# A change to a kernel

A Trainium2 kernel in Tile. Each change is traced through the code before it is run; then its result is given, and at the end why.

## The inputs

From the reference program:

~~~python
D_MODEL = 1024
BATCH = 1
SEQ = 1024
DEPTH = 2
CTX_LEN = 256
GRID_W = 64
EPS = 1e-6
SSD_HEADS = 16
SSD_HEAD_DIM = 64
SSD_WIDTH = SSD_HEADS * SSD_HEAD_DIM
SSD_GROUPS = 2
SSD_STATE = 128
SSD_CONV = 5
SSD_CHUNK = 128
SSD_XBC = SSD_WIDTH + 2 * SSD_GROUPS * SSD_STATE
DT_MIN = 0.001
DT_MAX = 0.1
ATT_HEADS = 8
ATT_KV_HEADS = 2
ATT_HEAD_DIM = 64
ATT_WIDTH = ATT_HEADS * ATT_HEAD_DIM
ATT_KV_WIDTH = ATT_KV_HEADS * ATT_HEAD_DIM
WINDOW = 128
ATT_BLOCK = 128
ROPE_BASE = 10000.0
CONV_WIDTH = 512
CONV_KERNEL = 31
MIX_WIDTH = SSD_WIDTH + ATT_WIDTH + CONV_WIDTH
IN_SIZES = (SSD_XBC, SSD_WIDTH, 2 * SSD_HEADS, ATT_WIDTH, ATT_KV_WIDTH, ATT_KV_WIDTH, ATT_WIDTH, 2 * CONV_WIDTH, CONV_WIDTH)
IN_WIDTH = sum(IN_SIZES)
kernel_name = 'hybrid_ssd_swa_conformer_prefix_block'
_drawn_inputs = setup_inputs
def setup_inputs(seed: int = 0) -> dict:
    key = jax.random.key(seed)
    ks = jax.random.split(key, 24)
    f32 = jnp.float32
    def nrm(k, shape, s):
        return jax.random.normal(k, shape, f32) * s
    u = jax.random.uniform(ks[10], (DEPTH, 2, SSD_HEADS), f32)
    dt0 = jnp.exp(u * (math.log(DT_MAX) - math.log(DT_MIN)) + math.log(DT_MIN))
    return {
        'x': nrm(ks[0], (BATCH, SEQ, D_MODEL), 1.0),
        'c': nrm(ks[1], (BATCH, D_MODEL), 1.0),
        'ctx': nrm(ks[2], (BATCH, CTX_LEN, D_MODEL), 1.0),
        'c_ctx': nrm(ks[3], (D_MODEL,), 1.0),
        'w_mod': nrm(ks[4], (DEPTH, D_MODEL, 3 * D_MODEL), 0.5 * D_MODEL ** -0.5),
        'b_mod': nrm(ks[5], (DEPTH, 3 * D_MODEL), 0.02),
        'norm_w': 1.0 + nrm(ks[6], (DEPTH, D_MODEL), 0.02),
        'w_in': nrm(ks[7], (DEPTH, D_MODEL, IN_WIDTH), D_MODEL ** -0.5),
        'ssd_conv_w': nrm(ks[8], (DEPTH, SSD_CONV, SSD_XBC), SSD_CONV ** -0.5),
        'ssd_conv_b': nrm(ks[9], (DEPTH, SSD_XBC), 0.02),
        'ssd_dt_bias': dt0 + jnp.log(-jnp.expm1(-dt0)),
        'ssd_a_log': jnp.log(jax.random.uniform(ks[11], (DEPTH, 2, SSD_HEADS), f32, 1.0, 16.0)),
        'ssd_d': 1.0 + nrm(ks[12], (DEPTH, SSD_HEADS), 0.1),
        'ssd_norm_w': 1.0 + nrm(ks[13], (DEPTH, SSD_WIDTH), 0.02),
        'attn_sink': nrm(ks[14], (DEPTH, ATT_HEADS), 0.5),
        'conv_dw_w': nrm(ks[15], (DEPTH, CONV_KERNEL, CONV_WIDTH), CONV_KERNEL ** -0.5),
        'conv_dw_b': nrm(ks[16], (DEPTH, CONV_WIDTH), 0.02),
        'conv_ln_w': 1.0 + nrm(ks[17], (DEPTH, CONV_WIDTH), 0.02),
        'conv_ln_b': nrm(ks[18], (DEPTH, CONV_WIDTH), 0.02),
        'conv_pw_w': nrm(ks[19], (DEPTH, CONV_WIDTH, CONV_WIDTH), CONV_WIDTH ** -0.5),
        'conv_pw_b': nrm(ks[20], (DEPTH, CONV_WIDTH), 0.02),
        'w_out': nrm(ks[21], (DEPTH, MIX_WIDTH, D_MODEL), MIX_WIDTH ** -0.5),
        'final_norm_w': 1.0 + nrm(ks[22], (D_MODEL,), 0.02),
    }
def setup_inputs(seed=0):
    import zlib
    import numpy as np
    out = dict(_drawn_inputs(seed))
    spreads = {}
    factors = {'ctx': 4.62,
     'norm_w': 6.397,
     'ssd_conv_b': 6.573,
     'ssd_d': 5.122,
     'ssd_norm_w': 8.0,
     'attn_sink': 8.0,
     'conv_dw_b': 8.0,
     'conv_ln_w': 8.0,
     'conv_ln_b': 8.0,
     'conv_pw_b': 8.0,
     'final_norm_w': 2.815}
    for name, (base, spread) in spreads.items():
        noise = np.random.default_rng([zlib.crc32(name.encode()), seed]).standard_normal(out[name].shape)
        drawn = base * np.exp(spread * noise) if base else spread * noise
        out[name] = jnp.asarray(drawn.astype(out[name].dtype))
    for name, factor in factors.items():
        out[name] = (out[name] * factor).astype(out[name].dtype)
    return out
~~~

## The kernel

This version passes the check below. Parts that the changes do not touch are left out, as marked.

~~~python
from contextlib import ExitStack
import numpy as np
import concourse.bass as bass
import concourse.tile as tile
from concourse import mybir
from concourse.masks import make_identity
F32 = mybir.dt.float32
F32R = mybir.dt.float32r
BF16 = mybir.dt.bfloat16
I32 = mybir.dt.int32
AF = mybir.ActivationFunctionType
ALU = mybir.AluOpType
PSUM = bass.MemoryType.PSUM
DRAM = bass.MemoryType.DRAM
P = 128
DEPTH = 2
SEQ = 1024
CTX = 256
T = SEQ + CTX
NCH = T // P
D = 1024
KD = D // P
EPS = 1e-6
NEG = -3.0e38
C_X, C_B, C_C, C_Z, C_DT = 0, 1024, 1280, 1536, 2560
C_Q, C_K, C_V, C_AG = 2592, 3104, 3232, 3360
C_VAL, C_GT, C_CG = 3872, 4384, 4896
CTXB = (0, 256)
LATB = ((256, 512), (768, 512))
ALLB = (CTXB,) + LATB
R_BMOD, R_NW, R_CW, R_CB, R_SNW, R_DWB, R_LNW, R_LNB, R_PWB = 0, 24, 32, 92, 104, 112, 116, 120, 124
TCARGS = dict(schedule_with_timeline_sim=True)
RA = 1340
NW = 4
NR = 4
NRA = 3
AHEAD = 4000
WAHEAD = 1500
HEAD = 300
SEP = (4, 2, 2, 2, 9)
def build(tc, A, out, stop=None, dbg=None):
# ... lines 42 to 44 left out
    def pool(name, bufs=1, space=None, stack=es, side=None):
        kw = {}
        if space is not None:
            kw["space"] = space
        if space is not DRAM:
            kw["reuse_waits"] = "tile"
        if side is not None:
            kw["side"] = side
        return stack.enter_context(tc.tile_pool(name=name, bufs=bufs, **kw))
# ... lines 54 to 58 left out
    def f32(ap):
        return ap.bitcast(F32)
    def f32r(ap):
        return ap.bitcast(F32R)
    def mm(o, l, r, start=True, stop=True):
        nc.tensor.matmul(o, l, r, start=start, stop=stop)
    def flat(ap):
        return ap.rearrange("p a b -> p (a b)")
    ident = cp.tile([P, P], F32, name="ident")
    make_identity(nc, ident)
    identb = cp.tile([P, P], BF16, name="identb")
    nc.vector.tensor_copy(out=identb, in_=ident)
    ones = cp.tile([P, P], F32, name="ones")
    nc.gpsimd.memset(ones, 1.0)
    triu = cp.tile([P, P], F32, name="triu")
    nc.gpsimd.affine_select(out=triu, in_=ones, compare_op=ALU.is_ge, fill=0.0, base=0, pattern=[[1, P]], channel_multiplier=-1)
    tril = cp.tile([P, P], F32, name="tril")
    nc.gpsimd.affine_select(out=tril, in_=ones, compare_op=ALU.is_ge, fill=0.0, base=0, pattern=[[-1, P]], channel_multiplier=1)
    mask_lt = cp.tile([P, P], BF16, name="mask_lt")
    mask_gt = cp.tile([P, P], BF16, name="mask_gt")
    nc.vector.tensor_scalar(out=mask_lt, in0=triu, scalar1=-1.0, scalar2=-NEG, op0=ALU.add, op1=ALU.mult)
    nc.vector.tensor_scalar(out=mask_gt, in0=tril, scalar1=-1.0, scalar2=-NEG, op0=ALU.add, op1=ALU.mult)
    sel_c = cp.tile([P, 16], BF16, name="sel_c")
    sel_f = cp.tile([P, 16], F32, name="sel_f")
    nc.vector.tensor_reduce(out=sel_f, in_=ident[:, 0:96].rearrange("p (a b) -> p b a", b=16), axis=mybir.AxisListType.X, op=ALU.add)
    nc.vector.tensor_copy(out=sel_c, in_=sel_f)
    sel2 = cp.tile([P, 2], F32, name="sel2")
# ... lines 86 to 89 left out
    sc32 = cp.tile([P, KD, 32], F32, name="sc32")
    modT = [cp.tile([P, 24, 2], F32, name=f"mod{l}") for l in range(DEPTH)]
    gmod = [cp.tile([P, KD, 2], F32, name=f"gmod{l}") for l in range(DEPTH)]
    rlate = cp.tile([P, 4], F32, name="rlate")
    ystat = cp.tile([P, 2, NCH], F32, name="ystat")
    xTd = [dp.tile([P, KD, T], F32, name=f"xT{l}") for l in range(DEPTH)]
    oTd = [dp.tile([P, 16, T], F32, name=f"oT{l}") for l in range(DEPTH)]
    yTd = [dp.tile([P, KD, T], F32, name=f"yT{l}") for l in range(DEPTH)]
    csd = [dp.tile([2, 3, 2, 2, 4, T], BF16, name=f"cs{l}") for l in range(DEPTH)]
    glTd = [dp.tile([P, RA], F32, name=f"glT{l}") for l in range(DEPTH)]
    agd = [dp.tile([P, 4, T], F32, name=f"ag{l}") for l in range(DEPTH)]
    uTd = [dp.tile([P, 4, T], F32, name=f"uT{l}") for l in range(DEPTH)]
    def shift(l, d, ci):
        return modT[l][:, d, ci:ci + 1]
    def gate(l, d, ci):
        return modT[l][:, 16 + d, ci:ci + 1]
    def mod_rows(ps, get):
        for k in range(KD):
            j = k % 4
            mm(ps[32 * j:32 * j + 32, :], sc32[:, k, :], get(k), start=(k < 4), stop=(k >= 4))
    def mod_finish(l, qs, ps_list, pm):
        for q, ps in zip(qs, ps_list):
            for i in range(4):
                mm(pm[:, (q % 2 * 4 + i) * 2:(q % 2 * 4 + i) * 2 + 2], ps[:, i * P:(i + 1) * P], sel2)
        return pm
    def mod_apply(l, part, pm):
        m0 = part * 8
        nc.vector.tensor_tensor(out=modT[l][:, m0:m0 + 8, :], in0=pm[:, 0:16].rearrange("p (a b) -> p a b", b=2),
                                in1=vec1[l][:, R_BMOD + m0:R_BMOD + m0 + 8].unsqueeze(2).to_broadcast([P, 8, 2]), op=ALU.add)
        if part == 1:
            scale_vec(l)
    def scale_vec(l):
        nc.vector.scalar_tensor_tensor(out=gmod[l], in0=modT[l][:, 8:16, :], scalar=1.0,
                                       in1=vec1[l][:, R_NW:R_NW + 8].unsqueeze(2).to_broadcast([P, KD, 2]), op0=ALU.add, op1=ALU.mult)
    hcur = {}
    def h_tiles(l):
        if l not in hcur:
            hcur[l] = ([hp.tile([P, T], F32R, tag="hA", name=f"hh{d}") for d in range(KD)],
                       [hp.tile([P, T], F32R, tag="hB", name=f"hl{d}") for d in range(KD)])
        return hcur[l]
    def norm_h(l, off, n, xs, r):
        hi, lo = h_tiles(l)
        ci = 1 if off < CTX else 0
        for d in range(KD):
            h = hi[d][:, off:off + n]
            t = xs[d]
            nc.vector.scalar_tensor_tensor(out=t, in0=xs[d], scalar=gmod[l][:, d, ci:ci + 1], in1=r, op0=ALU.mult, op1=ALU.mult)
            nc.scalar.activation(out=h, in_=t, func=AF.Identity, bias=shift(l, d, ci))
            nc.vector.scalar_tensor_tensor(out=lo[d][:, off:off + n], in0=t, scalar=shift(l, d, ci), in1=f32(h), op0=ALU.add, op1=ALU.subtract)
    def rsqrt(t, ms, count):
        y, x, a, b = (t[:, i, :] for i in range(4))
        nc.vector.tensor_scalar(out=x, in0=ms, scalar1=1.0 / count, scalar2=EPS, op0=ALU.mult, op1=ALU.add)
        nc.vector.tensor_scalar(out=y.bitcast(I32), in0=x.bitcast(I32), scalar1=-0.5, scalar2=1597463007.0, op0=ALU.mult, op1=ALU.add)
        for _ in range(4):
            nc.vector.scalar_tensor_tensor(out=a, in0=y, scalar=-0.5, in1=y, op0=ALU.mult, op1=ALU.mult)
            nc.vector.tensor_tensor(out=b, in0=a, in1=x, op=ALU.mult)
            nc.vector.scalar_tensor_tensor(out=y, in0=b, scalar=1.5, in1=y, op0=ALU.add, op1=ALU.mult)
        return y
    class SumSq:
        def __init__(self, np_, n, bufs=3, width=512):
            self.np_, self.n, self.acc, self.new, self.bufs, self.width = np_, n, None, None, bufs, width
        def add(self, ap):
            sq = self.np_.tile([P, self.width], F32, tag="sq", name="sq", bufs=self.bufs)
            s = sq[:, 0:self.n]
            nc.scalar.activation(out=s, in_=ap, func=AF.Square)
            if self.acc is None:
                self.acc = s
                return
            if self.new is not None:
                nc.gpsimd.tensor_tensor(out=self.acc, in0=self.acc, in1=self.new, op=ALU.add)
            self.new = s
        def rsqrt(self, ps, count):
            nb = self.n // P
            nc.gpsimd.tensor_tensor(out=self.acc, in0=self.acc, in1=self.new, op=ALU.add)
            for i in range(nb):
                mm(ps[:, i:i + 1], self.acc[:, i * P:(i + 1) * P], ones[:, 0:1])
            t = self.np_.tile([P, 4, 4], F32, tag="nt", name="nt", bufs=2)
            return rsqrt(t[:, :, 0:nb], ps[:, 0:nb], count)
        def rows(self, ps, count, cols=None):
            r = self.rsqrt(ps if cols is None else cols, count)
            for i in range(self.n // P):
                mm(ps[:, i * P:(i + 1) * P], r[:, i:i + 1].to_broadcast([P, P]), ident)
            return ps[:, 0:self.n]
    with ExitStack() as st:
        ip = pool("init", 1, None, st)
        ipp = pool("initp", 1, PSUM, st)
        def tr():
            return ipp.tile([P, 512], F32, tag="tr", name="tr", bufs=3)
        r3 = ip.tile([16, P], F32, name="r3")
        nc.sync.dma_start(out=r3[0:8], in_=A["c"].rearrange("b (r p) -> (b r) p", p=P))
        nc.sync.dma_start(out=r3[8:16], in_=A["c_ctx"].rearrange("(r p) -> r p", p=P))
        xtok = []
        for c in range(NCH):
            t = ip.tile([P, D], F32, tag="xtok", name="xtok", bufs=14)
# ... lines 184 to 187 left out
        for part in (1, 0):
            for q in (part * 2, part * 2 + 1):
                for kk in range(4):
                    wm = ip.tile([P, 2, 512], F32, tag="wm", name="wm", bufs=7)
# ... lines 192 to 195 left out
        vec3 = ip.tile([P, 16], F32, name="vec3")
        nc.vector.tensor_copy(out=vec3, in_=pt[:, 0:16])
        nc.gpsimd.memset(sc32, 0.0)
        th = ip.tile([P, 16], F32, name="th")
# ... lines 200 to 202 left out
        def vectors(l):
            r1 = ip.tile([P, P], F32, tag="r1", name="r1", bufs=2)
# ... lines 205 to 216 left out
            r2 = ip.tile([124, P], F32, tag="r2", name="r2", bufs=2)
# ... lines 218 to 221 left out
            v1 = cp.tile([P, P], F32, name=f"vec1_{l}")
            v2 = cp.tile([P, 31, 4], F32, name=f"vec2_{l}")
# ... lines 224 to 229 left out
            for lst, nm, n in ((alog, "ssd_a_log", 32), (dtb, "ssd_dt_bias", 32), (dvec, "ssd_d", 16), (sinkv, "attn_sink", 8)):
                t = cp.tile([P, n], F32, name=f"{nm}{l}")
# ... lines 232 to 236 left out
            t = cp.tile([P, 8], F32, name=f"nsink{l}")
# ... lines 238 to 243 left out
        xraw = [hp.tile([P, T], F32, tag="hB", name=f"xr{d}") for d in range(KD)]
        hi, lo = h_tiles(0)
        ssq = ip.tile([P, NCH], F32, name="ssq")
        junk = hi[0][:, 0:D]
        xch = {}
        for off, n in ALLB:
# ... lines 250 to 252 left out
            nt = ip.tile([P, 4, 4], F32, tag="nt", name="nt", bufs=2)
# ... lines 254 to 257 left out
            else:
                rb = pj.tile([P, 512], F32, tag="pj", name="rb")
                for c in range(c0, c1):
                    mm(rb[:, (c - c0) * P:(c - c0 + 1) * P], rq[:, c - c0:c - c0 + 1].to_broadcast([P, P]), ident)
                rs = ip.tile([P, n], F32, tag=f"rs{off}", name="rs")
                nc.scalar.activation(out=rs, in_=rb[:, 0:n], func=AF.Copy)
            for d in range(KD):
# ... lines 265 to 270 left out
                if not late:
                    per = D // n
                    if d % per == 0:
                        xt = ip.tile([P, D], F32, tag="xtok", name="xch", bufs=14)
                    xx = xch[off, d] = xt[:, d % per * n:(d % per + 1) * n]
                    nc.vector.tensor_tensor(out=xx, in0=pt[:, 0:n], in1=rs, op=ALU.mult)
        for part in (1, 0):
            mrs = []
            qs = (part * 2, part * 2 + 1)
            for q in qs:
                ps = ipp.tile([P, 512], F32, tag="tm", name="tm", bufs=3)
                mod_rows(ps, lambda k: wms[q, k // 2][:, k % 2, :])
                mr = ip.tile([P, 512], F32, tag="mr", name="mr", bufs=2)
                nc.scalar.activation(out=mr, in_=ps, func=AF.Copy)
                mrs.append(mr)
            mod_apply(0, part, mod_finish(0, qs, mrs, ipp.tile([P, 512], F32, tag="tm", name="tm", bufs=3)))
        for off, n in ALLB[0:2]:
# ... lines 288 to 301 left out
    def split_unit(dmas, m=P, w=4):
        with tc.high_priority(WAHEAD):
            raw = wp.tile([P, 4, P], F32, tag="wr", name="wr", bufs=NR)
            hi = wp.tile([P, 4, P], F32R, tag="wh", name="wh")
            lo = wp.tile([P, 4, P], F32R, tag="wl", name="wl")
            dmas(raw)
            nc.scalar.activation(out=hi[:, :, 0:m], in_=raw[:, :, 0:m], func=AF.Copy)
            low_eng.reverse()
            low_eng[0].tensor_tensor(out=lo[:, :, 0:m], in0=raw[:, :, 0:m], in1=f32(hi[:, :, 0:m]), op=ALU.subtract)
        return hi, lo
    def load_w(l, cols, m=P):
        v = A["w_in"][l].rearrange("(k p) c -> p k c", p=P)
        units = []
        for u in range(2):
            def dmas(raw, u=u):
                o = 0
                for c0, w in cols:
                    nc.sync.dma_start(out=raw[:, :, o:o + w], in_=v[:, u * 4:u * 4 + 4, c0:c0 + w])
                    o += w
            units.append(split_unit(dmas, m))
        return units
# ... lines 323 to 328 left out
            def dmas(raw, u=u):
                if u == 2:
                    for g in range(2):
                        r0 = 1024 + g * 256
                        nc.sync.dma_start(out=raw[g * 64:(g + 1) * 64, :, :], in_=w[r0:r0 + 256, c].rearrange("(r p) c -> p r c", p=64))
                else:
                    nc.sync.dma_start(out=raw, in_=v[:, u * 4:u * 4 + 4, c])
            units.append(split_unit(dmas))
        return units
    def gemm1(units, rh, rl, n, m=P, order=None):
        ps = pj.tile([P, 512], F32, tag="pj", name="pj")
        o = ps[0:m, 0:n]
        ks = order or list(range(len(units) * 4))
        for k in ks:
            wh, wl = units[k // 4]
            h, w_ = rh(k), wh[:, k % 4, 0:m]
            mm(o, w_, h, start=(k == ks[0]), stop=False)
            mm(o, w_, rl(k), start=False, stop=False)
            mm(o, wl[:, k % 4, 0:m], h, start=False, stop=(k == ks[-1]))
        return o
    def gemm(l, units, blocks, use, m=P):
        hi, lo = hcur[l]
        for off, n in blocks:
            use(off, n, gemm1(units, lambda k: hi[k][:, off:off + n], lambda k: lo[k][:, off:off + n], n, m))
# ... lines 353 to 370 left out
    def conv31(l, j, u, g):
        n = u.shape[1]
        nc.scalar.activation(out=u, in_=g[:, 0:n], func=AF.Identity, scale=vec2[l][:, 0, j:j + 1], bias=vec1[l][:, R_DWB + j:R_DWB + j + 1])
        for t in range(1, 31):
            nc.vector.scalar_tensor_tensor(out=u, in0=g[:, t:t + n], scalar=vec2[l][:, t, j:j + 1], in1=u, op0=ALU.mult, op1=ALU.add)
    def hp_ops():
        res = []
        for k in range(16):
            t = hp.tile([P, T], F32R, tag="hA" if k < 8 else "hB", name="hx")
            res.append((t[:, 0:512], t[:, 512:1024]))
        return res
    class Modulation:
        def __init__(self, todo, mp):
            self.todo, self.mp, self.prev = list(todo), mp, None
        def tick(self):
            if not self.todo and self.prev is None:
                return
            ps = pj.tile([P, 512], F32, tag="pj", name="pm")
            if self.prev is not None:
                l, m, mr = self.prev
                self.prev = None
                mm(ps[:, 256:258], mr, sel2)
                nc.scalar.activation(out=modT[l][:, m, :], in_=ps[:, 256:258], func=AF.Identity, bias=vec1[l][:, R_BMOD + m:R_BMOD + m + 1])
                if m == 15:
                    scale_vec(l)
            if self.todo:
                l, m = self.todo.pop(0)
                us = []
                for u in range(2):
                    with tc.high_priority(WAHEAD):
                        t = wp.tile([P, 4, P], F32, tag="wr", name="wm", bufs=NR)
                        nc.sync.dma_start(out=t, in_=A["w_mod"][l].rearrange("(k p) c -> p k c", p=P)[:, u * 4:u * 4 + 4, m * P:(m + 1) * P])
                    us.append(t)
                for k in range(KD):
                    j = k % 4
                    mm(ps[32 * j:32 * j + 32, 0:P], sc32[:, k, :], us[k // 4][:, k % 4, :], start=(k < 4), stop=(k >= 4))
                mr = self.mp.tile([P, P], F32, tag="mr", name="mr", bufs=2)
                nc.scalar.activation(out=mr, in_=ps[:, 0:P], func=AF.Copy)
                self.prev = (l, m, mr)
    def ssd_section(l, last):
        v1 = vec1[l]
        gblocks = LATB if last else ALLB
        with ExitStack() as st:
            sp = pool(f"sd{l}", 1, None, st)
            pp = pool(f"sdp{l}", 1, PSUM, st)
            def sm():
                return pp.tile([P, 512], F32, tag="sm", name="sm", bufs=3)
            mod = Modulation([(0, m) for m in range(16, 24)] + [(1, m) for m in range(24)] if l == 0 else [], sp)
            w = load_w(l, ((C_DT, 32),), m=32)
            def use_dt(off, n, ps):
                nc.scalar.activation(out=dtr[0:32, off:off + n], in_=ps, func=AF.Copy)
            def ra(name):
                return sp.tile([P, RA], F32, tag="ra", name=name, bufs=NRA)
            def conv5_parts(col, j, dst=None):
# ... lines 425 to 430 left out
                def use(off, n, ps):
                    o = off + 2 if off < CTX else off + 6
                    nc.scalar.activation(out=raw[:, o:o + n], in_=ps, func=AF.Copy)
                    i0, o0, n = {0: (0, 0, 256), 256: (260, 256, 510), 768: (770, 766, 514)}[off]
                    acc = sp.tile([P, 516], F32, tag="ac", name="acc", bufs=2)[:, 0:n]
                    nc.scalar.activation(out=acc, in_=raw[:, i0:i0 + n], func=AF.Identity, scale=v1[:, R_CW + j:R_CW + j + 1], bias=v1[:, R_CB + j:R_CB + j + 1])
                    for t in range(1, 5):
                        cw = R_CW + 12 * t + j
                        nc.vector.scalar_tensor_tensor(out=acc, in0=raw[:, i0 + t:i0 + t + n], scalar=v1[:, cw:cw + 1], in1=acc, op0=ALU.mult, op1=ALU.add)
                    d = dst[:, o0:o0 + n]
                    nc.scalar.activation(out=d, in_=acc, func=AF.Tanh)
                    nc.vector.scalar_tensor_tensor(out=d, in0=d, scalar=1.0, in1=acc, op0=ALU.add, op1=ALU.mult)
                return dst, lambda blocks: gemm(l, w, blocks, use)
            def conv5(col, j, dst=None):
                dst, part = conv5_parts(col, j, dst)
                part(ALLB)
                mod.tick()
                return dst
            dtr = ra("dtr")
            xs = []
            for d in range(KD):
                x = sp.tile([P, 512], F32, tag="xk", name="xs", bufs=7)
# ... lines 453 to 468 left out
            def d1(name, keep=False, dt_=F32):
                if keep:
                    return sp.tile([P, NCH * 32], F32, tag=name, name=name)
                t = sp.tile([P, 512], dt_, tag="xk", name=name, bufs=7)
                return t[:, 0:NCH * 32]
            def v3(ap):
                return ap.rearrange("p (c j) -> p c j", j=32)
            def bc(t):
                return t.unsqueeze(1).to_broadcast([P, NCH, 32])
# ... lines 478 to 520 left out
            L = []
            for g in range(2):
                qq = sp.tile([P, NCH, P], BF16, tag=("cbs", "btok")[g], name="qq")
                def v4(ap):
                    return ap.rearrange("p c (d j) -> p c d j", d=2)
# ... lines 526 to 533 left out
                lt = sp.tile([P, T], BF16, tag=f"L{g}", name="L")
                for b0 in range(0, NCH, 4):
                    nb = min(4, NCH - b0)
                    pr = pp.tile([P, 1024], BF16, tag="sm", name="pr", bufs=3)
# ... lines 538 to 543 left out
            def conv_gemm(j):
# ... lines 545 to 551 left out
                for off, n in gblocks:
                    h, lw = (lambda k: hi[k][:, off:off + n]), (lambda k: lo[k][:, off:off + n])
                    sg = sp.tile([P, 512], F32, tag="sz", name="sg", bufs=3)
# ... lines 555 to 558 left out
                def taps():
                    for off, n in gblocks:
                        u0 = off if off < CTX else off + 30
                        u = sp.tile([P, 512], F32, tag="u", name="u", bufs=2)[:, 0:n]
                        conv31(l, j, u, gl[:, u0:u0 + n + 30])
                        nc.sync.dma_start(out=uTd[l][:, j, off:off + n], in_=u)
                def keep():
                    g0 = 0 if gblocks[0][0] < CTX else CTX + 30
                    nc.sync.dma_start(out=glTd[l][:, g0:], in_=gl[:, g0:])
                if j == 3:
                    return keep
                return taps
            def gate_gemm(r):
                w = load_w(l, ((C_AG + r * 64, 64), (C_AG + 256 + r * 64, 64)))
                def use(off, n, ps):
                    t = sp.tile([P, 512], F32, tag="sz", name="ag", bufs=3)[:, 0:n]
                    nc.scalar.activation(out=t, in_=ps, func=AF.Copy)
                    nc.scalar.dma_start(out=agd[l][:, r, off:off + n], in_=t)
                gemm(l, w, gblocks, use)
            groups = {}
            def bc_group(g):
                bt = conv5(C_B + g * P, 8 + g) if g else bt0
                btok = sp.tile([P, NCH, P], F32, tag="btok", name="btok")
                for b0 in range(0, NCH, 4):
                    nb = min(4, NCH - b0)
                    ps = sm()
                    for c in range(b0, b0 + nb):
                        nc.tensor.transpose(ps[:, (c - b0) * P:(c - b0 + 1) * P], bt[:, c * P:(c + 1) * P], ident)
                    nc.scalar.activation(out=flat(btok[:, b0:b0 + nb, :]), in_=ps[:, 0:nb * P], func=AF.Copy)
                ct = conv5(C_C + g * P, 10 + g, sp.tile([P, T], F32, tag="ct", name="ct"))
                cbs = sp.tile([P, NCH, P], F32, tag="cbs", name="cbs")
                for b0 in range(0, NCH, 4):
                    nb = min(4, NCH - b0)
                    ps = sm()
                    for c in range(b0, b0 + nb):
                        mm(ps[:, (c - b0) * P:(c - b0 + 1) * P], bt[:, c * P:(c + 1) * P], ct[:, c * P:(c + 1) * P])
                    nc.scalar.activation(out=flat(cbs[:, b0:b0 + nb, :]), in_=ps[:, 0:nb * P], func=AF.Copy)
                groups[g] = (btok, ct, cbs)
            def inputs(i):
                xk = [sp.tile([P, 2, 256], F32, tag="xk", name="xk", bufs=7) for _ in range(5)]
                for jj in range(2):
                    acc = conv5(C_X + (2 * i + jj) * P, 2 * i + jj)
                    for b0 in range(0, NCH, 4):
                        nb = min(4, NCH - b0)
                        ps = sm()
                        for c in range(b0, b0 + nb):
                            nc.tensor.transpose(ps[:, (c - b0) * P:(c - b0 + 1) * P], acc[:, c * P:(c + 1) * P], ident)
                        for q in range(nb // 2):
                            nc.scalar.activation(out=xk[b0 // 2 + q][:, :, jj * P:(jj + 1) * P], in_=ps[:, q * 256:(q + 1) * 256].rearrange("p (a b) -> p a b", b=P), func=AF.Copy)
                return xk
            def half(i, xk):
# ... lines 610 to 613 left out
                def sel4(t):
                    return t.rearrange("p (d h) -> p d h", d=2)[:, :, 4 * hf:4 * hf + 4]
                Rs = []
                for _ in range(2):
                    R = sp.tile([P, 2, 4, P], BF16, tag="R", name="R", bufs=2)
                    nc.vector.tensor_copy(out=R, in_=sel4(sel_c).unsqueeze(3).to_broadcast([P, 2, 4, P]))
                    Rs.append(R)
                def xc(c):
                    return xk[c // 2][:, c % 2, :].rearrange("p (h q) -> p h q", q=64)
                def hb(arr, c, d):
                    return arr[:, c, 16 * d + H0:16 * d + H0 + 4].unsqueeze(2).to_broadcast([P, 4, 64])
                def h3(ap):
                    return ap.rearrange("p (h q) -> p h q", q=64)
                yp = {}
                nv = [0]
                def diag(c):
                    R = Rs[nv[0] % 2]
# ... lines 631 to 634 left out
                    for dd in range(2):
                        pc = pp.tile([P, 4, P], F32, tag="pc", name="pc", bufs=2)
                        mm(pc, lt[0:99, c * P:(c + 1) * P], R[0:99, dd], start=True, stop=False)
                        mm(pc, identb, (mask_lt, mask_gt)[dd].unsqueeze(1).to_broadcast([P, 4, P]), start=False, stop=True)
                        e = sp.tile([P, 4, P], F32, tag="ex", name="ex", bufs=3)
# ... lines 640 to 644 left out
                def visit(c, d, yo, first):
                    if first and c // 2 not in yp:
                        yp[c // 2] = sp.tile([P, 2, 256], F32, tag="yp", name="yp", bufs=4)
# ... lines 648 to 650 left out
                    if yo is not None:
                        ye = sp.tile([P, 256], F32, tag="ye", name="ye", bufs=2)
                        nc.vector.tensor_tensor(out=h3(ye), in0=h3(yo), in1=hb(ecs3, c, d), op=ALU.mult)
                        nc.gpsimd.tensor_tensor(out=y, in0=y, in1=ye, op=ALU.add)
                    if not first:
# ... lines 656 to 661 left out
                        yT = sp.tile([P, 2, P], F32, tag="yT", name="yT", bufs=2)
                        nc.scalar.activation(out=yT, in_=ps[:, 0:256].rearrange("p (a b) -> p a b", b=P), func=AF.Copy, scale=0.5)
                        nc.scalar.dma_start(out=yTd[l][:, 2 * i:2 * i + 2, c * P:(c + 1) * P], in_=yT)
                S = None
                seen = set()
                steps = [(0, 1), (1, 0)] + [(2 + k, 9 - k) for k in range(8)]
                for si, (cf, cb) in enumerate(steps):
                    need_y = not (last and si < 2)
                    yo = None
                    if need_y and S is not None:
                        yo = pp.tile([P, 2, 256], F32, tag="yo", name="yo", bufs=1)
                        for d, c in ((0, cf), (1, cb)):
                            mm(yo[:, d, :], ct[:, c * P:(c + 1) * P], S[:, d, :])
                    if si < 9:
                        stp = sm()
                        for d, c in ((0, cf), (1, cb)):
                            xs = sp.tile([P, 256], F32, tag="xs", name="xs", bufs=2)
                            nc.gpsimd.tensor_tensor(out=h3(xs), in0=xc(c), in1=hb(ws3, c, d), op=ALU.mult)
                            mm(stp[:, d * 256:(d + 1) * 256], btok[:, c, :], xs)
                        sn = sp.tile([P, 2, 256], F32, tag="S", name="S", bufs=2)
# ... lines 682 to 687 left out
                        S = sn
# ... lines 689 to 703 left out
            for r in range(4):
                gate_gemm(r)
            while mod.todo or mod.prev:
                mod.tick()
    def att_section(l, last):
        SW = [i ^ 16 for i in range(32)]
        SG = 3
        v1 = vec1[l]
        qblocks = LATB if last else ALLB
        first = []
        with ExitStack() as st:
            sa = pool(f"ata{l}", 1, None, st)
            pp = pool(f"atp{l}", 1, PSUM, st)
            KH = [sa.tile([P, T], F32R, name=f"kh{g}") for g in range(2)]
            KL = [sa.tile([P, T], F32R, name=f"kl{g}") for g in range(2)]
            qt = sa.tile([P, 4, T], F32, name="qt")
            nident = sa.tile([P, P], BF16, name="nident")
            nc.vector.tensor_scalar_mul(out=nident, in0=identb, scalar1=-1.0)
            vtok = sa.tile([P, NCH, P], F32, name="vtok")
            with ExitStack() as st2:
                sb = pool(f"atb{l}", 2, None, st2)
                cos = sb.tile([P, SEQ], F32, name="cos", bufs=1)
                sin = sb.tile([P, SEQ], F32, name="sin", bufs=1)
                nc.sync.dma_start(out=cos, in_=A["rope_cos"])
                nc.sync.dma_start(out=sin, in_=A["rope_sin"])
                def rope(dst, off, n, ps):
                    if off < CTX:
                        nc.scalar.activation(out=dst, in_=ps, func=AF.Copy)
                        return
                    o = off - CTX
                    sh = sb.tile([P, 512], F32, tag="sh", name="sh")
                    nc.vector.stream_shuffle(out=sh[:, 0:n], in_=ps, mask=SW)
                    nc.vector.tensor_tensor(out=dst, in0=ps, in1=cos[:, o:o + n], op=ALU.mult)
                    nc.gpsimd.tensor_tensor(out=sh[:, 0:n], in0=sh[:, 0:n], in1=sin[:, o:o + n], op=ALU.mult)
                    nc.gpsimd.tensor_tensor(out=dst, in0=dst, in1=sh[:, 0:n], op=ALU.add)
                def use_k(off, n, ps):
                    kb = sb.tile([P, 512], F32, tag="kb", name="kb")
                    rope(kb[:, 0:n], off, n, ps)
                    cols = slice(off, off + n)
                    for g in range(2):
                        a, b = slice(g * 64, g * 64 + 64), slice(64 - g * 64, 128 - g * 64)
                        nc.scalar.activation(out=KH[g][a, cols], in_=kb[a, 0:n], func=AF.Copy, scale=-0.125)
                        nc.scalar.activation(out=KH[g][b, cols], in_=kb[a, 0:n], func=AF.Copy, scale=-0.125)
                        for q in (a, b):
                            nc.vector.scalar_tensor_tensor(out=KL[g][q, cols], in0=kb[a, 0:n], scalar=-0.125, in1=f32(KH[g][a, cols]), op0=ALU.mult, op1=ALU.subtract)
                gemm(l, load_w(l, ((C_K, P),)), ALLB, use_k)
                def use_v(off, n, ps):
                    vt = sb.tile([P, 512], F32, tag="kb", name="vt")
                    nc.scalar.activation(out=vt[:, 0:n], in_=ps, func=AF.Copy)
                    pt = pp.tile([P, 512], F32, tag="pt", name="pt", bufs=2)
                    for i in range(n // P):
                        nc.tensor.transpose(pt[:, i * P:(i + 1) * P], vt[:, i * P:(i + 1) * P], ident)
                    nc.vector.tensor_copy(out=flat(vtok[:, off // P:(off + n) // P, :]), in_=pt[:, 0:n])
                gemm(l, load_w(l, ((C_V, P),)), ALLB, use_v)
                for r in range(4):
                    w = load_w(l, ((C_Q + r * 64, 64), (C_Q + 256 + r * 64, 64)))
                    gemm(l, w, qblocks, lambda off, n, ps, r=r: rope(qt[:, r, off:off + n], off, n, ps))
            sp = pool(f"atc{l}", 1, None, st)
            def core(n):
# ... lines 763 to 768 left out
                for i, b in enumerate(kb):
                    if runs and runs[-1][0] + runs[-1][2] == b and i < 4:
                        runs[-1][2] += 1
                    else:
                        runs.append([b, i, 1])
                nk = len(kb)
                nb_ = slice(n * P, (n + 1) * P)
                Q = []
                for g in range(2):
                    a, b = slice(g * 64, g * 64 + 64), slice(64 - g * 64, 128 - g * 64)
                    t = sp.tile([P, 4, P], F32R, tag="Q", name="Q", bufs=3)
                    nc.scalar.activation(out=t[a], in_=qt[a, :, nb_], func=AF.Copy)
                    nc.vector.tensor_tensor(out=t[b], in0=qt[a, :, nb_], in1=f32(t[a]), op=ALU.subtract)
                    Q.append(t)
                sums = sp.tile([P, 5, 8], F32, tag="sums", name="sums", bufs=2)
                nm, sm_, ns = (sums[:, i, :] for i in range(3))
                op = pp.tile([P, 512], F32, tag="o", name="o")
                for g in range(2):
                    pr = []
                    def scores(o, r, b, cnt, fin, first=True):
                        for ki, K in enumerate((KH[g], KL[g])):
                            mm(o, Q[g][:, r, :], K[:, b * P:(b + cnt) * P], start=(first and ki == 0), stop=(fin and ki == 1))
                    if nk > 4:
                        s5 = pp.tile([P, 4, P], F32, tag="s5", name="s5")
# ... lines 793 to 795 left out
                        m5 = sp.tile([P, 4], F32, tag="m5", name="m5", bufs=2)
                        nc.vector.tensor_reduce(out=m5, in_=s5, axis=mybir.AxisListType.X, op=ALU.min)
                    for r in range(4):
                        s4 = pp.tile([P, 4, P], F32, tag="s4", name="s4", bufs=2)
# ... lines 800 to 807 left out
                        mx = sp.tile([P, 1], F32, tag="mx", name="mx", bufs=3)
                        nc.vector.tensor_reduce(out=mx, in_=s, axis=mybir.AxisListType.X, op=ALU.min)
                        nc.vector.scalar_tensor_tensor(out=nm[:, j:j + 1], in0=mx, scalar=nsink[l][:, j:j + 1], in1=m5[:, r:r + 1] if nk > 4 else mx, op0=ALU.min, op1=ALU.min)
                        p = sp.tile([P, 5, P], F32, tag="p", name="p", bufs=6)
# ... lines 812 to 815 left out
                    for i, b in enumerate(kb):
                        pt = pp.tile([P, 512], F32, tag="pt", name="pt", bufs=2)
                        for r in range(4):
                            nc.tensor.transpose(pt[:, r * P:(r + 1) * P], pr[r][:, i, :], ident)
                        ptt = sp.tile([P, 512], F32, tag="ptt", name="ptt", bufs=2)
                        if i % 2:
                            nc.vector.tensor_copy(out=ptt, in_=pt)
                        else:
                            nc.scalar.activation(out=ptt, in_=pt, func=AF.Copy)
                        mm(op[g * 64:(g + 1) * 64, :], vtok[:, b, g * 64:(g + 1) * 64], ptt, start=(i == 0), stop=(i == nk - 1))
                nc.vector.tensor_tensor(out=ns, in0=sinkv[l], in1=nm, op=ALU.add)
# ... lines 827 to 831 left out
                rb = pp.tile([P, 512], F32, tag="pt", name="rb", bufs=2)
# ... lines 833 to 836 left out
                rs = sp.tile([P, 512], F32, tag="ptt", name="rs", bufs=2)
                nc.scalar.activation(out=rs, in_=rb, func=AF.Copy)
                nc.vector.tensor_tensor(out=qt[:, :, nb_], in0=op.rearrange("p (a b) -> p a b", b=P), in1=rs.rearrange("p (a b) -> p a b", b=P), op=ALU.mult)
            def att_gate(off, n):
                for r in range(4):
                    g = sp.tile([P, 512], F32, tag="sg", name="g", bufs=SG)[:, 0:n]
                    sz = sp.tile([P, 512], F32, tag="sg", name="sz", bufs=SG)[:, 0:n]
                    nc.sync.dma_start(out=g, in_=agd[l][:, r, off:off + n])
                    nc.scalar.activation(out=sz, in_=g, func=AF.Tanh, scale=0.5)
                    nc.vector.scalar_tensor_tensor(out=sz, in0=sz, scalar=1.0, in1=g, op0=ALU.add, op1=ALU.mult)
                    nc.gpsimd.tensor_tensor(out=sz, in0=qt[:, r, off:off + n], in1=sz, op=ALU.mult)
                    nc.sync.dma_start(out=oTd[l][:, 8 + r, off:off + n], in_=sz)
            def z_gate(J):
                w = load_w(l, ((C_Z + J * P, P),))
                acc = sacc[0]
                if J % 4 == 0:
                    acc = sacc[0] = sp.tile([P, T], F32, tag="acc", name="acc")
                def use_z(off, n, ps):
                    sz = sp.tile([P, 512], F32, tag="sg", name="sz", bufs=SG)[:, 0:n]
                    y = sp.tile([P, 512], F32, tag="sg", name="y", bufs=SG)[:, 0:n]
                    nc.sync.dma_start(out=y, in_=yTd[l][:, J, off:off + n])
                    nc.scalar.activation(out=sz, in_=ps, func=AF.Tanh, scale=0.5)
                    nc.vector.scalar_tensor_tensor(out=sz, in0=sz, scalar=1.0, in1=ps, op0=ALU.add, op1=ALU.mult)
                    nc.gpsimd.tensor_tensor(out=y, in0=y, in1=sz, op=ALU.mult)
                    nc.sync.dma_start(out=oTd[l][:, J, off:off + n], in_=y)
                    ac = acc[:, off:off + n]
                    if J % 4 == 0:
                        nc.scalar.activation(out=ac, in_=y, func=AF.Square)
                    else:
                        nc.scalar.activation(out=sz, in_=y, func=AF.Square)
                        nc.gpsimd.tensor_tensor(out=ac, in0=ac, in1=sz, op=ALU.add)
                for blk in qblocks:
                    gemm(l, w, (blk,), use_z)
                    yield
            def z_stat(J):
                acc = sacc[0]
                c0 = qblocks[0][0] // P
                ps = pj.tile([P, 512], F32, tag="pj", name="pz")
                for c in range(c0, NCH):
                    mm(ps[:, c:c + 1], acc[:, c * P:(c + 1) * P], ones[:, 0:1])
                t = sp.tile([P, 4, NCH], F32, tag="nt", name="yn", bufs=2)
                nc.vector.tensor_copy(out=ystat[:, J // 4, c0:], in_=rsqrt(t[:, :, c0:], ps[:, c0:NCH], 512))
            sacc = [None]
            def conv_norm(off, n, us):
                nc.sync.dma_start(out=us[:, 0:3, :], in_=uTd[l][:, 0:3, off:off + n])
                g = sp.tile([P, 544], F32, tag="sq", name="gl", bufs=3)[:, 0:n + 30]
                u0 = off if off < CTX else off + 30
                nc.sync.dma_start(out=g, in_=glTd[l][:, u0:u0 + n + 30])
                conv31(l, 3, us[:, 3, :], g)
                yield
                sm1 = sp.tile([P, 544], F32, tag="sq", name="sq", bufs=3)[:, 0:n]
                nc.gpsimd.tensor_tensor(out=sm1, in0=us[:, 0, :], in1=us[:, 1, :], op=ALU.add)
                nc.gpsimd.tensor_tensor(out=sm1, in0=sm1, in1=us[:, 2, :], op=ALU.add)
                nc.gpsimd.tensor_tensor(out=sm1, in0=sm1, in1=us[:, 3, :], op=ALU.add)
                yield
                pm = pj.tile([P, 512], F32, tag="pj", name="pm")[:, 0:n]
                mm(pm, ones, sm1)
# ... lines 894 to 896 left out
                for k in range(4):
                    ss.add(us[:, k, :])
                yield
                r = ss.rsqrt(pj.tile([P, 512], F32, tag="pj", name="pv"), 512)
                yield
                pv = pj.tile([P, 512], F32, tag="pj", name="pv")[:, 0:n]
                for i in range(n // P):
# ... lines 904 to 906 left out
                for k in range(4):
                    th = sp.tile([P, 544], F32, tag="sq", name="th", bufs=3)[:, 0:n]
                    nc.scalar.activation(out=us[:, k, :], in_=us[:, k, :], func=AF.Identity, scale=v1[:, R_LNW + k:R_LNW + k + 1], bias=v1[:, R_LNB + k:R_LNB + k + 1])
                    nc.scalar.activation(out=th, in_=us[:, k, :], func=AF.Tanh)
                    nc.vector.scalar_tensor_tensor(out=us[:, k, :], in0=th, scalar=1.0, in1=us[:, k, :], op0=ALU.add, op1=ALU.mult)
            def conv_gate(m, off, n, sg):
                hi, lo = hcur[l]
                w = load_w(l, ((C_CG + m * P, P),))
                ps = gemm1(w, lambda k: hi[k][:, off:off + n], lambda k: lo[k][:, off:off + n], n)
                nc.scalar.activation(out=sg, in_=ps, func=AF.Tanh, scale=0.5)
                nc.vector.scalar_tensor_tensor(out=sg, in0=sg, scalar=1.0, in1=ps, op0=ALU.add, op1=ALU.mult)
            def conv_out(m, off, n, us, sg):
                pw = wp.tile([P, 4, P], F32, tag="wr", name="pw", bufs=NR)
                nc.sync.dma_start(out=pw, in_=A["conv_pw_w"][l].rearrange("(k p) c -> p k c", p=P)[:, :, m * P:(m + 1) * P])
                po = pj.tile([P, 512], F32, tag="pj", name="po")[:, 0:n]
                for k in range(4):
                    mm(po, pw[:, k, :], us[:, k, :], start=(k == 0), stop=(k == 3))
                nc.vector.scalar_tensor_tensor(out=sg, in0=po, scalar=v1[:, R_PWB + m:R_PWB + m + 1], in1=sg, op0=ALU.add, op1=ALU.mult)
                nc.sync.dma_start(out=oTd[l][:, 12 + m, off:off + n], in_=sg)
            def conv_tail(off, n, us):
                for m in range(4):
                    sg = sp.tile([P, 512], F32, tag="sg", name="sg", bufs=SG)[:, 0:n]
                    conv_gate(m, off, n, sg)
                    conv_out(m, off, n, us, sg)
            def rest():
                def units():
                    for J in range(8):
                        yield from z_gate(J)
                        if J % 4 == 3:
                            z_stat(J)
                un = units()
                for off, n in qblocks:
                    us = sp.tile([P, 4, 512], F32, tag="us", name="us")[:, :, 0:n]
                    for _, k in zip(conv_norm(off, n, us), SEP):
                        for _ in range(k):
                            next(un, None)
                            yield
                    if off + n < T:
                        conv_tail(off, n, us)
                        yield
                for _ in un:
                    yield
                acc = sp.tile([P, T], F32, tag="acc", name="acc")
                sgs = [acc[:, 0:n], acc[:, n:2 * n]] + [sp.tile([P, 544], F32, tag="sq", name="sgl", bufs=3)[:, 0:n] for _ in range(2)]
                for m in range(4):
                    conv_gate(m, off, n, sgs[m])
                ops = hp_ops()
                stage(l, 256, 512, ops, range(16), lambda: flat(sp.tile([P, 5, P], F32, tag="p", name="raw", bufs=6)),
                      lambda: pp.tile([P, 512], F32, tag="pt", name="rg", bufs=2))
                for m in range(4):
                    conv_out(m, off, n, us, sgs[m])
                first.extend(ops)
            fl = rest()
            blocks = list(qblocks)
            for n in range(2 if last else 0, NCH):
# ... lines 962 to 965 left out
                if (n + 1) * P == sum(blocks[0]):
                    att_gate(*blocks.pop(0))
# ... lines 968 to 970 left out
    def out_section(l, last, o0):
        RX = 9
        low_eng[:] = [nc.vector, nc.gpsimd]
        with ExitStack() as st:
            sp = pool(f"ou{l}", 1, None, st)
            pp = pool(f"oup{l}", 2, PSUM, st)
            def ring(name):
                return sp.tile([P, 512], F32, tag="rx", name=name, bufs=RX)
            def raw_tile():
                return sp.tile([P, 512], F32, tag="raw", name="raw", bufs=4)
            def row_tile():
                return pp.tile([P, 512], F32, tag="ms", name="rg")
            def ho():
                return sp.tile([P, 2, 512], F32R, tag="ho", name="ho", bufs=16)
            def products(off, n, ops, ks):
# ... lines 986 to 988 left out
                for d in range(KD):
                    xb = ring("xb")[:, 0:n]
                    nc.sync.dma_start(out=xb, in_=xTd[l][:, d, off:off + n])
                    ps = gemm1(load_wo(l, d), lambda k: ops[k][0], lambda k: ops[k][1], n, order=ks)
                    nc.vector.scalar_tensor_tensor(out=xb, in0=ps, scalar=gate(l, d, ci), in1=xb, op0=ALU.mult, op1=ALU.add)
                    if not last:
                        nc.sync.dma_start(out=xTd[l + 1][:, d, off:off + n], in_=xb)
                    ss.add(xb)
                    xs.append(xb)
                ps = pp.tile([P, 512], F32, tag="ms", name="ms")
# ... lines 999 to 1002 left out
            def finish(off, n, xs, r):
# ... lines 1004 to 1006 left out
                for i in range(n // P):
                    ot = hp.tile([P, T], F32, tag="hA", name="ot")[:, 0:D]
                    for q in range(2):
                        pt = pp.tile([P, 512], F32, tag="pt", name="pt", bufs=4)
# ... lines 1011 to 1015 left out
                        else:
                            nc.scalar.activation(out=ot[:, c], in_=pt, func=AF.Copy, scale=r[:, i:i + 1])
                            nc.gpsimd.tensor_tensor(out=ot[:, c], in0=ot[:, c], in1=fnw[:, c], op=ALU.mult)
                    t0 = off - CTX + i * P
                    nc.sync.dma_start(out=out[0, t0:t0 + P, :], in_=ot)
            ks = list(range(16))
            if last:
                o1 = [ho() for _ in ks]
# ... lines 1024 to 1026 left out
                fnw = hp.tile([P, T], F32, tag="hB", name="fnw")[:, 0:D]
# ... lines 1028 to 1049 left out
    for l in range(DEPTH):
        last = l == DEPTH - 1
        if "h" in dbg and l == dbg.get("layer", 0):
            for d in range(KD):
                nc.sync.dma_start(out=dbg["h"][d], in_=f32(hcur[l][0][d]))
        if stop == (l, "h"):
            break
# ... lines 1057 to 1065 left out
    if "o" in dbg:
        lo_, hi_, c0 = dbg["orange"]
        nc.sync.dma_start(out=dbg["o"][:, lo_:hi_, c0:T], in_=oTd[dbg.get("layer", 0)][:, lo_:hi_, c0:T])
    es.close()
def rope_tables():
# ... lines 1071 to 1085 left out
_INS = ["x", "c", "ctx", "c_ctx", "w_mod", "b_mod", "norm_w", "w_in", "ssd_conv_w", "ssd_conv_b", "ssd_dt_bias",
        "ssd_a_log", "ssd_d", "ssd_norm_w", "attn_sink", "conv_dw_w", "conv_dw_b", "conv_ln_w", "conv_ln_b",
        "conv_pw_w", "conv_pw_b", "w_out", "final_norm_w"]
def kernel(**inputs):
    import concourse.bacc as bacc
    from concourse.bass_utils import run_bass_kernel_spmd
    nc = bacc.Bacc("TRN2", target_bir_lowering=False, num_devices=1)
    arrays, A = {}, {}
# ... lines 1094 to 1096 left out
    for n, a in feeds.items():
        arrays[n] = a
        A[n] = nc.dram_tensor(n, a.shape, mybir.dt.from_np(a.dtype), kind="ExternalInput").ap()
    out = nc.dram_tensor("out", (1, SEQ, D), F32, kind="ExternalOutput").ap()
# ... lines 1101 to 1105 left out
~~~

## The check

Each version is built for the chip and then run in the instruction-level simulator with its race detector on. The run must end, and the outputs must be finite and agree with the reference within bounds. A version can fail by a data race, a semaphore race, a deadlock, NaN or inf, wrong values, a read of memory that it has not written, or a refusal by the build. The simulator fills memory that was never written with NaN and refuses most reads of bytes that still belong to an earlier tile. Tile gives a tile its slot at its first write; tiles of one tag take their slots in the order in which the code first writes them, while other ready work may be reordered; a deadlock over slots is found when the kernel is built.

## Change 1, to the kernel above

~~~diff
--- before.py
+++ after.py
@@ -37,6 +37,7 @@
 AHEAD = 4000
 WAHEAD = 1500
 HEAD = 300
+NAG = (2, 2)
 SEP = (4, 2, 2, 2, 9)
 def build(tc, A, out, stop=None, dbg=None):
     nc = tc.nc
@@ -701,7 +702,7 @@
                 taps()
                 if i == 1:
                     bc_group(1)
-            for r in range(4):
+            for r in range(NAG[l]):
                 gate_gemm(r)
             while mod.todo or mod.prev:
                 mod.tick()
@@ -846,6 +847,15 @@
                     nc.vector.scalar_tensor_tensor(out=sz, in0=sz, scalar=1.0, in1=g, op0=ALU.add, op1=ALU.mult)
                     nc.gpsimd.tensor_tensor(out=sz, in0=qt[:, r, off:off + n], in1=sz, op=ALU.mult)
                     nc.sync.dma_start(out=oTd[l][:, 8 + r, off:off + n], in_=sz)
+            def gate_gemm(r):
+                w = load_w(l, ((C_AG + r * 64, 64), (C_AG + 256 + r * 64, 64)))
+                def use(off, n, ps):
+                    t = sp.tile([P, 512], F32, tag="sg", name="ag", bufs=SG)[:, 0:n]
+                    nc.scalar.activation(out=t, in_=ps, func=AF.Copy)
+                    nc.sync.dma_start(out=agd[l][:, r, off:off + n], in_=t)
+                for blk in qblocks:
+                    gemm(l, w, (blk,), use)
+                    yield
             def z_gate(J):
                 w = load_w(l, ((C_Z + J * P, P),))
                 acc = sacc[0]
@@ -930,9 +940,12 @@
                     conv_out(m, off, n, us, sg)
             def rest():
                 def units():
+                    rs = list(range(NAG[l], 4))
                     for J in range(8):
                         yield from z_gate(J)
                         if J % 4 == 3:
+                            for _ in range((len(rs) + 1) // 2 if J == 3 else len(rs)):
+                                yield from gate_gemm(rs.pop(0))
                             z_stat(J)
                 un = units()
                 for off, n in qblocks:
@@ -946,6 +959,8 @@
                         yield
                 for _ in un:
                     yield
+                for blk in qblocks:
+                    att_gate(*blk)
                 acc = sp.tile([P, T], F32, tag="acc", name="acc")
                 sgs = [acc[:, 0:n], acc[:, n:2 * n]] + [sp.tile([P, 544], F32, tag="sq", name="sgl", bufs=3)[:, 0:n] for _ in range(2)]
                 for m in range(4):
@@ -957,14 +972,11 @@
                     conv_out(m, off, n, us, sgs[m])
                 first.extend(ops)
             fl = rest()
-            blocks = list(qblocks)
             for n in range(2 if last else 0, NCH):
                 with tc.high_priority(AHEAD):
                     core(n)
                 next(fl, None)
                 next(fl, None)
-                if (n + 1) * P == sum(blocks[0]):
-                    att_gate(*blocks.pop(0))
             for _ in fl:
                 pass
         return first
~~~

### Trace

1. Hunks in the diff's order.
- Module level: `NAG = (2, 2)` is added, one entry per layer.
- `ssd_section`: `for r in range(NAG[l])` leaves r = 0, 1 there. These touch tags `wr`, `wh`, `wl`, `pj`, `sz`, and `agd[l]` rows 0 and 1.
- `att_section`: a new generator `gate_gemm(r)` uses `wr/wh/wl`, `pj`, `sg` (3 slots), and writes `agd[l][:, r]` through `nc.sync`.
- `units()`: `rs` is added, and gate generators run after J = 3 and J = 7, before `z_stat(J)`.
- `rest()`: `att_gate` runs for every block after `units` is drained and before `acc`/`sgs`.
- Main loop: `blocks` and the per-block `att_gate` calls go away.

2. Coverage of `agd` rows. `rs = list(range(2, 4))` = [2, 3]. At J = 3 the count is (2 + 1) // 2 = 1, so r = 2 is popped. At J = 7 `len(rs)` is 1, so r = 3 is popped. The `range` argument is evaluated once, before the pop. Rows 0 and 1 come from `ssd_section`, traced before `att_section`. All four rows are written exactly once.

3. Columns of `agd`. Layer 0 has `qblocks = ALLB`, giving 0..256, 256..768 and 768..1280. Layer 1 has `LATB`, and `att_gate` there iterates the same `qblocks`. In `ssd_section`, `gblocks` follows the same rule from `last`. No column is read that was not written.

4. Is `att_gate` now traced before some `core(n)` has put its result in `qt`? The same `qt[:, :, nb_]` first holds the roped query and is then overwritten by `core`. A generator that reached `att_gate` early would read queries and give wrong values, because Tile orders by trace order. The main loop draws twice per core: 20 draws in layer 0, and 16 in layer 1 (n = 2..9).

5. Count of yields, layer 0. The printed part of `conv_norm` has four yields: after `conv31`, after the `sm1` sums, after `ss.add`, after `ss.rsqrt`. With SEP values 4, 2, 2, 2 these give 10 outer yields per block, each reached even if `next(un, None)` finds nothing. Block (0, 256): 10 plus 1 after `conv_tail`, 11. Block (256, 512): 11, total 22. Draw 20 therefore stops before the third block even begins. `att_gate` runs only inside `for _ in fl`, after all ten cores.

6. Count of yields, layer 1. Block (256, 512): 11. Block (768, 512): 10, and `off + n < T` is false. That is 21 before `for _ in un`, so `att_gate` is reached on draw 22 at the earliest, past the 16 draws. Lines 894–896 and 904–906 of `conv_norm` are left out; another yield there would only push `att_gate` later. The question from step 4 is answered by these counts in both layers.

7. Are r = 2 and r = 3 of `agd` written in trace order before that `att_gate`? Layer 0 units: 8 × 3 + 2 × 3 = 30, consumed 10 per block, 30 in all. The generator is then suspended at the last yield of `gate_gemm(3)`, whose gemm and DMA were already traced. `for _ in un` resumes it, runs `z_stat(7)` and ends. Layer 1 units: 8 × 2 + 2 × 2 = 20, consumed 20, same position. The write precedes the read, and both are accesses to a tracked DRAM tile, so Tile puts the completion wait between them. The Trainium skill, in "DMA: Bandwidth & Descriptors", says that placing two DMAs on one queue does not order a later read after an earlier write; the ordering here comes from that generated wait, not from both being on `nc.sync`.

8. `z_stat` moved behind a gate unit. `acc` has one slot. In layer 1, `z_gate(0..3)` take 8 units, `gate_gemm(2)` takes 2, and `conv_tail` of block (256, 512) is traced before `z_stat(3)`. Does anything take `acc` in between? `conv_tail` uses `sg`, `wr`, `wh`, `wl` and `pj` only. The next `acc` tile is created at J = 4, after `z_stat(3)`, and `sacc[0]` still names the old one until then. The final `acc` in `rest` comes after `z_stat(7)`. `ystat` columns for both halves are written before `stage` is traced.

9. Tag `sg`, three slots. `gate_gemm` makes one tile per block, filled by ScalarE and released by the DMA before the yield's successor needs more. `z_gate` holds two, `att_gate` two per r, `conv_tail` one. None is held across a yield. Could `att_gate`'s `sz`, waiting on `qt`, block a core? The printed part of `core` uses `Q`, `sums`, `m5`, `mx`, `p`, `ptt` and PSUM tags, and never `sg`. Later `sg` users wait for the cores, but no core waits for them. Lines 763–768, 793–795, 800–807, 812–815, 827–831 and 833–836 of `core` are left out and are unchanged.

10. Weight slots. `gate_gemm` keeps two units of `wh`/`wl` over its blocks, as `z_gate` does. Layer 0 reaches the first `conv_tail` after unit 10, one block into J = 3. The second comes after unit 20: J = 3 ends at 12, the gate at 15, J = 4 at 18, so two blocks into J = 5. Before the change unit 20 lay two blocks into J = 6. In both versions one two-unit set is still awaited while `conv_gate` loads others. In layer 1 unit 10 is the last block of the gate, so its weights have no reader left. The number of sets alive does not rise.

11. `h` tiles. `gemm` reads `hcur[l]`, which lives in `hA`/`hB`. The new readers come before `ops = hp_ops()`, which takes those tags anew, and the reuse waits cover the readers. Layer 1 uses `hcur[1]` for `z_gate` already.

12. `att_gate` against `stage`. `stage(l, 256, 512, ops, range(16))` needs `oTd` rows 8..11 of that block. They are written by the new `att_gate` loop, traced just above. The loop variable is `blk`, so `off, n` stay (768, 512) and `sgs` cuts `acc` at 512 and 1024, inside 1280. The body of `stage` is left out; its call is unchanged.

13. Operands and space. `t` is SBUF F32, read from PSUM by ScalarE with F32 on both sides; the output has 128 partitions and up to 512 columns. GpSimd in `att_gate` touches only SBUF. No new tag or larger shape appears, so SBUF and PSUM totals stay. Columns C_AG + 256 + 3·64 + 64 = 3872 end exactly at C_VAL.

14. Engine split in `split_unit`: `low_eng.reverse()` is called twice per `load_w`, so moving whole `load_w` calls leaves the order of `low_eng` as it was. Both engines may subtract SBUF tiles.

15. Weighing. No fault was found. The riskiest new access is the read of `qt` in the postponed `att_gate`; it is closed by the draws (20 and 16) falling short of the 32 and 21 yields that precede it. Next is `agd` row 3, closed by `for _ in un` finishing first. What remains open is slot pressure under the scheduler with the changed interleaving, where nothing printed forms a cycle. The forecast is that the version will pass.

Verdict before the run: it passes the check (chance of passing: 88 in 100).

### Result

The version passed the check.

## Why change 1 passed

A near version produced NaN or inf:

~~~text
NonfiniteError: ag0_111 has 32768 nan elements, 100%
~~~

From that version to this one:

~~~diff
--- before.py
+++ after.py
@@ -960,4 +960,6 @@
                 for _ in un:
                     yield
+                for blk in qblocks:
+                    att_gate(*blk)
                 acc = sp.tile([P, T], F32, tag="acc", name="acc")
                 sgs = [acc[:, 0:n], acc[:, n:2 * n]] + [sp.tile([P, 544], F32, tag="sq", name="sgl", bufs=3)[:, 0:n] for _ in range(2)]
@@ -971,5 +973,4 @@
                 first.extend(ops)
             fl = rest()
-            blocks = list(qblocks)
             for n in range(2 if last else 0, NCH):
                 with tc.high_priority(AHEAD):
@@ -977,6 +978,4 @@
                 next(fl, None)
                 next(fl, None)
-                if (n + 1) * P == sum(blocks[0]):
-                    att_gate(*blocks.pop(0))
             for _ in fl:
                 pass
~~~

The easiest break is trace order on `agd`. Rows 2 and 3 are now written by the generator `gate_gemm(r)`, which `units()` starts only after `z_gate(3)` and `z_gate(7)`. `att_gate` reads all four rows. Placed after `for _ in un:` in `rest()`, it is traced once every unit is exhausted, so each read follows its write and Tile orders the pair. It must also follow every `core(n)` of its block, which overwrites `qt`. The main loop draws 20 times in layer 0 and 16 in layer 1, while at least 32 and 21 yields come first.

The near version kept `if (n + 1) * P == sum(blocks[0])` with `att_gate(*blocks.pop(0))`. In layer 0 that fires at n = 1, after 4 draws and so 4 units. `gate_gemm(2)` begins only after 12 units (4 values of J × 3 blocks). The message says `ag0_111 has 32768 nan elements, 100%`, and 32768 = 128 × 256 is one row over block (0, 256). The code names `agd[0]` as `ag0`, so that is the tile; the message does not name the row, but r = 2 is the first row read that has no write traced before it. The deciding rule, that a read traced before its write sees unwritten memory, comes from the code and the simulator's NaN fill.

The trace in hindsight. The forecast was right. Step 7 decided it, with steps 4 to 6 securing `qt`. Steps 5 to 8 and 10 count only the printed yields of `conv_norm`. `SEP` has a fifth value, 9, that the trace left unexplained; a fifth yield in the left-out lines would make 19 yields per block in place of 10. Step 6 allowed for this and the conclusion survives, but the unit positions in steps 8 and 10 would shift. Step 9 also leaned on left-out lines of `core`. The pass settles the slot-pressure doubt of step 15 for the build and the simulator; a chip was not run.

To carry over. When the producer of a DRAM tile moves into a lazily drawn generator, count the draws made before each consumer is traced, and check that every row the consumer reads has already been written.
